# A change to a kernel

A Trainium2 kernel in raw Bass. Each change is traced through the code before it is run; then its result is given, and at the end why.

## The inputs

From the reference program:

~~~python
D_MODEL = 1024
BATCH = 1
SEQ = 512
DEPTH = 2
DEC_BATCH = 8
DEC_SEQ = 16
PAST_LEN = 512
CHUNK = 64
WINDOW = 128
N_WIN_CHUNKS = WINDOW // CHUNK
HEAD_DIM = 64
HEADS_A = 8
KV_HEADS_A = 2
GROUP = HEADS_A // KV_HEADS_A
SWA_SCALE = HEAD_DIM ** -0.5
HEADS_B = 8
Q_LORA = 384
KV_LORA = 128
NOPE_DIM = 64
ROPE_DIM = 32
V_DIM = 64
MLA_SCALE = (NOPE_DIM + ROPE_DIM) ** -0.5
ROPE_THETA = 10000.0
Q_BLOCK = 128
IN_SPLITS = (HEADS_A * HEAD_DIM, KV_HEADS_A * HEAD_DIM, KV_HEADS_A * HEAD_DIM, Q_LORA, KV_LORA, ROPE_DIM)
IN_W = sum(IN_SPLITS)
NUM_BUCKETS = 32
MAX_DIST = 128
D_FF = 2816
CONV_W = 3
ALPHA = (2 * DEPTH) ** 0.25
BETA = (8 * DEPTH) ** -0.25
LN_EPS = 1e-5
RMS_EPS = 1e-6
kernel_name = 'hybrid_swa_mla_convglu_stream_step'
f32 = jnp.float32
_drawn_inputs = setup_inputs
def setup_inputs(seed: int = 0) -> dict:
    key = jax.random.key(seed)
    ks = iter(jax.random.split(key, 32))
    def nrm(shape, scale):
        return jax.random.normal(next(ks), shape, f32) * scale
    L = DEPTH
    return {
        'x_prompt': nrm((BATCH, SEQ, D_MODEL), 1.0),
        'x_sample': nrm((DEC_BATCH, DEC_SEQ, D_MODEL), 1.0),
        'cache_swa_k': nrm((L, DEC_BATCH, WINDOW, KV_HEADS_A, HEAD_DIM), 1.0),
        'cache_swa_v': nrm((L, DEC_BATCH, WINDOW, KV_HEADS_A, HEAD_DIM), 1.0),
        'cache_mla_ckv': nrm((L, DEC_BATCH, PAST_LEN, KV_LORA), 1.0),
        'cache_mla_krope': nrm((L, DEC_BATCH, PAST_LEN, ROPE_DIM), 1.0),
        'state_conv': nrm((L, DEC_BATCH, CONV_W - 1, D_FF), 1.0),
        'rel_bias': nrm((NUM_BUCKETS, HEADS_A), 0.5),
        'w_in': nrm((L, D_MODEL, IN_W), D_MODEL ** -0.5),
        'attn_sinks': nrm((L, HEADS_A), 1.0),
        'q_norm': 1.0 + nrm((L, Q_LORA), 0.02),
        'w_uq': nrm((L, Q_LORA, HEADS_B, NOPE_DIM + ROPE_DIM), Q_LORA ** -0.5),
        'kv_norm': 1.0 + nrm((L, KV_LORA), 0.02),
        'w_uk': nrm((L, KV_LORA, HEADS_B, NOPE_DIM), KV_LORA ** -0.5),
        'w_uv': nrm((L, KV_LORA, HEADS_B, V_DIM), KV_LORA ** -0.5),
        'w_proj_a': nrm((L, HEADS_A * HEAD_DIM, D_MODEL), (HEADS_A * HEAD_DIM) ** -0.5),
        'w_proj_b': nrm((L, HEADS_B * V_DIM, D_MODEL), (HEADS_B * V_DIM) ** -0.5),
        'w_gate': nrm((L, D_MODEL, 2 * D_MODEL), D_MODEL ** -0.5),
        'b_gate': nrm((L, 2 * D_MODEL), 0.02),
        'w_out': nrm((L, D_MODEL, D_MODEL), D_MODEL ** -0.5 * BETA),
        'ln1_g': 1.0 + nrm((L, D_MODEL), 0.02),
        'ln1_b': nrm((L, D_MODEL), 0.02),
        'w_up': nrm((L, D_MODEL, 2 * D_FF), D_MODEL ** -0.5),
        'conv_w': nrm((L, CONV_W, D_FF), CONV_W ** -0.5),
        'conv_b': nrm((L, D_FF), 0.02),
        'w_down': nrm((L, D_FF, D_MODEL), D_FF ** -0.5 * BETA),
        'ln2_g': 1.0 + nrm((L, D_MODEL), 0.02),
        'ln2_b': nrm((L, D_MODEL), 0.02),
    }
def setup_inputs(seed=0):
    import zlib
    import numpy as np
    out = dict(_drawn_inputs(seed))
    spreads = {}
    factors = {'cache_mla_ckv': 2.826,
     'cache_mla_krope': 5.388,
     'rel_bias': 3.221,
     'attn_sinks': 8.0,
     'q_norm': 8.0,
     'kv_norm': 2.977,
     'b_gate': 8.0,
     'conv_b': 8.0}
    for name, (base, spread) in spreads.items():
        noise = np.random.default_rng([zlib.crc32(name.encode()), seed]).standard_normal(out[name].shape)
        drawn = base * np.exp(spread * noise) if base else spread * noise
        out[name] = __import__('jax').numpy.asarray(drawn.astype(out[name].dtype))
    for name, factor in factors.items():
        out[name] = (out[name] * factor).astype(out[name].dtype)
    return out
~~~

## The kernel

This version passes the check below. Parts that the changes do not touch are left out, as marked.

~~~python
from contextlib import ExitStack
import numpy as np
import concourse.bass as bass
from concourse import mybir
F32 = mybir.dt.float32
F32R = mybir.dt.float32r
ALU = mybir.AluOpType
ACT = mybir.ActivationFunctionType
AX = mybir.AxisListType.X
P = 128
DEPTH, D, SEQ, NREQ, TDEC, PAST, CHUNK, WINDOW = 2, 1024, 512, 8, 16, 512, 64, 128
TS = NREQ * TDEC
T = SEQ + TS
HT = T // 2
KD = D // P
HEADS, GROUPS, HD = 8, 2, 64
GH = HEADS // GROUPS
QL, KVL, ROPE, NOPE, VD = 384, 128, 32, 64, 64
KQ = QL // P
DFF, CW = 2816, 3
NF = DFF // P
F1, F2 = 12, 10
BUCKETS = 32
ALPHA = (2 * DEPTH) ** 0.25
SWA_SCALE = HD ** -0.5
MLA_SCALE = (NOPE + ROPE) ** -0.5
LN_EPS, RMS_EPS = 1e-5, 1e-6
NEG = -(2.0 ** 100)
NB = SEQ // P
WB = WINDOW + P
SKEYS = WINDOW + TDEC
BKEYS = PAST + TDEC
REL = 2 * P + WINDOW
PITCH = HEADS * REL
Z_W = [2048, 2048, 1024, 2048, 2048, 2048]
UQ_W = [1536, 1536]
GP_W = [(KD + KD // 2) * P] * 2
SLAB_W = (Z_W + UQ_W + GP_W * KD + [2048] * 4 + [2048] * F1 + [F1 * P] * KD + [2048] * F2 + [F2 * P] * KD)
NS = len(SLAB_W)
S_Z, S_UQ = 0, 6
S_GP = S_UQ + 2
S_OUT = S_GP + 2 * KD
# ... lines 43 to 48 left out
J_NOPE, J_ROPE, J_LAT, J_TOK = 13, 17, 21, 29
J_UV = 33
J_GP = J_UV + 4
J_OUT = J_GP + 4 * KD
J_UP1 = J_OUT + KD + 3
J_DN1 = J_UP1 + 2 * F1
J_UP2 = J_DN1 + KD
J_DN2 = J_UP2 + 2 * F2
NJ = J_DN2 + KD + 3
JC = 3
def before_norm(job0, k):
    return job0 + k + (k >= 2)
J_SHIFT, J_SUM, J_SQUARES = 2, KD + 1, KD + 2
USERS = ([(0, 1), (2, 3), (4, 4), (5, 6), (9, 10), (11, 12), (J_NOPE + 1, J_NOPE + 3), (J_ROPE + 1, J_ROPE + 3)]
         + [(J_GP + 2 * k, J_GP + 2 * k + 1) for k in range(2 * KD)]
         + [(before_norm(J_OUT, 2 * k), before_norm(J_OUT, 2 * k + 1)) for k in range(4)]
         + [(J_UP1 + 2 * k, J_UP1 + 2 * k + 1) for k in range(F1)] + [(J_DN1 + k,) * 2 for k in range(KD)]
         + [(J_UP2 + 2 * k, J_UP2 + 2 * k + 1) for k in range(F2)] + [(before_norm(J_DN2, k),) * 2 for k in range(KD)])
def half_slab(s, half):
    w = SLAB_W[s % NS]
    cut = KD * P if S_GP <= s < S_OUT else w // 2
    return slice(cut, w) if half else slice(0, cut)
V_CW, V_CB, V_BG = 0, CW * NF, (CW + 1) * NF
V_G1 = V_BG + 2 * KD
V_B1, V_G2, V_B2 = V_G1 + KD, V_G1 + 2 * KD, V_G1 + 3 * KD
V_QN = V_G1 + 4 * KD
V_KVN = V_QN + KQ
NV = V_KVN + 1
UNITS = [("Ap", i, g) for i in range(NB) for g in range(GROUPS)] + [("As", r, 0) for r in range(NREQ)]
# ... lines 78 to 82 left out
NU = len(UNITS)
BS_UNIT = [u for u, x in enumerate(UNITS) if x[0] == "Bs"]
AS_LAST = max(u for u, x in enumerate(UNITS) if x[0] == "As")
def build(nc, inp, out):
    ctx = ExitStack()
    with ctx:
        def sb(name, shape, dt=F32):
            return ctx.enter_context(nc.sbuf_tensor(name, shape, dt))
        x_hi = sb("x_hi", [P, KD, T], F32R)
        x_lo = sb("x_lo", [P, KD, T], F32R)
        w_raw = sb("w_raw", [P, 2, 2048])
        w_hi = sb("w_hi", [P, 2, 2048], F32R)
        w_lo = sb("w_lo", [P, 2, 2048], F32R)
        ident = sb("ident", [P, P])
        ones = sb("ones", [P, P])
        mask_q = sb("mask_q", [P, P])
# ... lines 99 to 114 left out
        def place(name, at, shape, dt=F32):
            size = int(np.prod(shape[1:]))
            used[0] = max(used[0], at + size)
            with ExitStack() as s:
                if at:
                    s.enter_context(nc.sbuf_tensor("below_" + name, [P, at], F32))
                return s.enter_context(nc.sbuf_tensor(name, shape, dt))
        TK = 5 * P
# ... lines 123 to 180 left out
        x_in = place("x_in", 16 * T, [P, KD, T])
        res = place("res", 16 * T, [P, KD, T])
# ... lines 183 to 188 left out
        EXT = 2 + SEQ + NREQ * (TDEC + 2)
        NC_ = EXT - 2
# ... lines 191 to 196 left out
        rel_sb = place("rel_sb", 0, [BUCKETS, HEADS * P])
        hot_sb = place("hot_sb", 2 * T, [BUCKETS, REL])
        tab_sb = place("tab_sb", 3 * T, [P, HEADS, REL])
        ctx.enter_context(nc.sbuf_tensor("arena", [P, used[0]], F32))
        ps = ctx.enter_context(nc.psum_tensor("ps", [P, 8, 512], F32))
        def sem(name):
            return ctx.enter_context(nc.semaphore(name))
        raw_loaded = [sem("raw_loaded0"), sem("raw_loaded1")]
        raw_free, whi_ready, wlo_ready = sem("raw_free"), sem("whi_ready"), sem("wlo_ready")
        job_done, job_taken = sem("job_done"), sem("job_taken")
        init_loaded, init_done = sem("init_loaded"), sem("init_done")
        table_done, table_stored, bias_loaded = sem("table_done"), sem("table_stored"), sem("bias_loaded")
        bias_tab, bias_masked = sem("bias_tab"), sem("bias_masked")
        par_loaded = sem("par_loaded")
        sinks_ready = sem("sinks_ready")
        sq_ready, rms_std, cq_scaled, cq_hi_ready, cq_lo_ready = (
            sem("sq_ready"), sem("rms_std"), sem("cq_scaled"), sem("cq_hi_ready"), sem("cq_lo_ready"))
        ckv_ready, kr_ready, qr_ready = sem("ckv_ready"), sem("kr_ready"), sem("qr_ready")
        bs_loaded = sem("bs_loaded")
        scores_done, peak_ready, exp_ready, probs_ready = (
# ... lines 217 to 223 left out
        added_d, added_sq, mean_ready, mean_sq, ln_std, centred, ln_scaled, xn_hi, xn_lo = (
            sem("added_d"), sem("added_sq"), sem("mean_ready"), sem("mean_sq"), sem("ln_std"), sem("centred"),
            sem("ln_scaled"), sem("xn_hi"), sem("xn_lo"))
        ext_ready, conv_ready, gelu_ready, fh_ready, fh_hi_ready, fh_lo_ready = (
            sem("ext_ready"), sem("conv_ready"), sem("gelu_ready"), sem("fh_ready"), sem("fh_hi_ready"),
            sem("fh_lo_ready"))
        ext_clear = sem("ext_clear")
        var_ready = sem("var_ready")
        stored, layer_done = sem("stored"), sem("layer_done")
        settled = sem("settled")
        y_ready = sem("y_ready")
        dve_chain = sem("dve_chain")
        N_STORE = 7
        N_PAR = 10
        table_dram = nc.dram_tensor("bias_table", (P * (PITCH + 1),), F32).ap()
        def halves(ap):
            return ap.rearrange("p (a n) -> p a n", a=2)
        def pair(n, parts=slice(0, P)):
            k = 2 * (n % 4)
            return ps[parts, k:k + 2, 0:HT]
        def flat(bank, n, parts=slice(0, P)):
            return ps[parts, bank:bank + 2, :].rearrange("p a n -> p (a n)")[:, 0:n]
        def settle(eng):
            eng.sem_inc(settled, 1)
        def turned_copy(u, half):
            kind, i, g = UNITS[u]
            b, bank = u % 2, 4 + half
# ... lines 251 to 264 left out
        def row(t, j):
            if isinstance(j, int):
                return t[:, j, :]
            return t[:, bass.ds(j, 1), :].rearrange("p a n -> p (a n)")
        def row4(t, j):
            if isinstance(j, int):
                return t[:, j]
            return t[:, bass.ds(j, 1)].rearrange("p a r n -> p (a r) n")
        block = ctx.enter_context(nc.Block())
        @block.sync
        def _(sp):
            for s in range(2):
                sp.dma_start(w_raw[:, s, 0:SLAB_W[s]], inp["slabs"][s, :, 0:SLAB_W[s]]).then_inc(raw_loaded[s], 16)
            sp.dma_start(x_in[:], inp["x_t"]).then_inc(init_loaded, 16)
            sp.dma_start(ident[:], inp["ident"]).then_inc(init_loaded, 16)
            sp.dma_start(ones[:], inp["ones"]).then_inc(init_loaded, 16)
            sp.dma_start(mask_q[:], inp["mask_q"]).then_inc(init_loaded, 16)
            sp.dma_start(rel_sb[:], inp["rel_bias"]).then_inc(init_loaded, 16)
            sp.dma_start(hot_sb[:], inp["hot"]).then_inc(init_loaded, 16)
            sp.wait_ge(bias_tab, 1)
            sp.dma_start(bass.AP(table_dram.tensor, 0, [[PITCH + 1, P], [1, PITCH]]),
                         tab_sb[:].rearrange("p h n -> p (h n)")).then_inc(table_stored, 16)
            sp.wait_ge(table_stored, 16)
            for h in range(HEADS):
                sp.dma_start(bias_s[h * TDEC:(h + 1) * TDEC, :],
                             bass.AP(table_dram.tensor, h * REL + P - 1, [[PITCH, TDEC], [1, SKEYS]])
                             ).then_inc(bias_loaded, 16)
            with sp.Fori(0, DEPTH) as layer:
                def load_slab(s, slab=None, first=None):
                    sp.wait_ge(raw_free, layer * NS + (s if slab is None else slab) + 1)
                    settle(sp)
                    w = SLAB_W[s % NS]
                    sp.dma_start(w_raw[:, s % 2, 0:w],
                                 inp["slabs"][bass.ds(layer * NS + (s if slab is None else slab), 1), :, 0:w]
                                 .rearrange("a p n -> p (a n)")).then_inc(raw_loaded[s % 2], 16)
                def load_loop(s0, n, per):
                    settle(sp)
                    with sp.Fori(0, n) as i:
                        for k in range(per):
                            load_slab(s0 + k, s0 + k + i * per)
                at = lambda name: inp[name][bass.ds(layer, 1)]
                sp.wait_ge(layer_done, layer + 1)
                settle(sp)
                sp.dma_start(vec[:], at("vec").rearrange("a p n -> p (a n)")).then_inc(par_loaded, 16)
                sp.dma_start(cos_t[:], inp["cos"]).then_inc(par_loaded, 16)
                sp.dma_start(sin_t[:], inp["sin"]).then_inc(par_loaded, 16)
                sp.dma_start(ukp[:], at("ukp").rearrange("a p h n -> p (a h) n")).then_inc(par_loaded, 16)
                sp.dma_start(bias_p[:], bass.AP(table_dram.tensor, P - 1, [[PITCH, P], [REL, HEADS], [1, WB]])
                             ).then_inc(bias_loaded, 16)
                sp.dma_start(uv[:], at("uv").rearrange("a p n -> p (a n)")).then_inc(par_loaded, 16)
                sp.dma_start(sink_p[:], at("sinks").rearrange("a p n -> p (a n)")).then_inc(par_loaded, 16)
                sp.dma_start(sink_s[:], at("sinks_s").rearrange("a p n -> p (a n)")).then_inc(par_loaded, 16)
                sp.dma_start(hist[:], at("hist").rearrange("a p f r c -> p (a f) r c")).then_inc(par_loaded, 16)
                for s in range(2, S_GP):
                    load_slab(s)
                sp.wait_ge(job_taken, layer * NJ + J_LAT + 2)
                settle(sp)
                sp.dma_start(kc_t[:], at("kc_t").rearrange("a p r n -> p (a r) n")).then_inc(par_loaded, 16)
                sp.dma_start(vc[:], at("vc").rearrange("a p r n -> p (a r) n")).then_inc(par_loaded, 16)
                sp.dma_start(out["kc_keep"][bass.ds(layer, 1)].rearrange("a p r n -> p (a r) n"),
                             at("kc_t").rearrange("a p r n -> p (a r) n")[:, :, TDEC:]).then_inc(stored, 16)
                sp.dma_start(out["vc_keep"][bass.ds(layer, 1)].rearrange("a p r n -> p (a r) n"),
                             at("vc").rearrange("a p r n -> p (a r) n")[TDEC:]).then_inc(stored, 16)
                load_slab(S_GP)
                load_slab(S_GP + 1)
                sp.wait_ge(job_taken, layer * NJ + J_VA + 2)
                settle(sp)
                sp.wait_ge(ckv_ready, layer + 1)
                settle(sp)
                sp.wait_ge(kr_ready, layer + 1)
                settle(sp)
                sp.dma_start(out["k"][bass.ds(layer, 1)].rearrange("a p n -> p (a n)"), k_t[:, SEQ - WINDOW:]
                             ).then_inc(stored, 16)
                sp.dma_start(out["v"][bass.ds(layer, 1)].rearrange("a p n -> p (a n)"), v_t[:, SEQ - WINDOW:]
                             ).then_inc(stored, 16)
                sp.dma_start(out["ckv"][bass.ds(layer, 1)].rearrange("a p n -> p (a n)"), ckv_t[:]).then_inc(stored, 16)
                sp.dma_start(out["kr"][bass.ds(layer, 1)].rearrange("a p n -> p (a n)"), kr_r[0:ROPE, :]
                             ).then_inc(stored, 16)
                for r in range(NREQ):
                    sp.wait_ge(scores_done, layer * NU + (AS_LAST if r == 0 else BS_UNIT[r - 1]) + 1)
# ... lines 345 to 359 left out
                load_loop(S_UP1, F1 // 2, 2)
                load_loop(S_DN1, KD // 2, 2)
                load_loop(S_UP2, F2 // 2, 2)
                load_loop(S_DN2, KD // 2, 2)
                load_slab(NS)
                load_slab(NS + 1)
                sp.wait_ge(ext_ready, layer * NF + NF)
                settle(sp)
                sp.dma_start(out["tail"][bass.ds(layer, 1)].rearrange("a p f n -> p (a f) n"), tail[:]).then_inc(stored, 16)
            sp.wait_ge(y_ready, KD)
            sp.dma_start(out["y_t"], res[:]).then_inc(stored, 16)
            sp.wait_ge(stored, 16 * (DEPTH * N_STORE + 1))
        @block.gpsimd
        def _(pool):
            pool.sem_inc(raw_free, 2)
            def low(s, slab, layer=0):
                for half in range(2):
                    c = half_slab(s, half)
                    pool.wait_ge(whi_ready, layer * (2 * NS) + slab * 2 + (half + 1))
                    pool.tensor_tensor(w_lo[:, s % 2, c], w_raw[:, s % 2, c],
                                       w_hi[:, s % 2, c].bitcast(F32), ALU.subtract).then_inc(wlo_ready, 1)
                pool.wait_ge(wlo_ready, layer * (2 * NS) + slab * 2 + 2)
                pool.sem_inc(raw_free, 1)
            low(0, 0)
            low(1, 1)
            with pool.Fori(0, DEPTH) as layer:
                def low_loop(s0, n):
                    with pool.Fori(0, n) as i:
                        for k in range(2):
                            low(s0 + k, s0 + k + i * 2, layer)
                def add_up(which, k):
                    base = (layer * 2 + which)
                    pool.wait_ge(shifted, base * KD + k + 1)
                    if k >= 2:
                        pool.wait_ge(added_d, base * (KD - 2) + k - 1)
                    pool.tensor_tensor(sum_d[:], res[:, 0, :] if k == 1 else sum_d[:], res[:, k, :], ALU.add
                                       ).then_inc(added_d, 1)
                    pool.wait_ge(sq_made, base * KD + k + 1)
                    if k >= 2:
                        pool.wait_ge(added_sq, base * (KD - 2) + k - 1)
                    pool.tensor_tensor(sum_sq[:], sq[:, 0, :] if k == 1 else sum_sq[:], sq[:, k % 2, :], ALU.add
                                       ).then_inc(added_sq, 1)
                for s in range(2, S_GP):
                    low(s, s, layer)
                low_loop(S_GP, KD)
                for k in range(3):
                    low(S_OUT + k, S_OUT + k, layer)
                add_up(0, 1)
                add_up(0, 2)
                low(S_OUT + 3, S_OUT + 3, layer)
                add_up(0, 3)
                add_up(0, 4)
                low(S_UP1, S_UP1, layer)
                add_up(0, 5)
                add_up(0, 6)
                low(S_UP1 + 1, S_UP1 + 1, layer)
                low_loop(S_UP1 + 2, F1 // 2 - 1)
                low_loop(S_DN1, KD // 2)
                low_loop(S_UP2, F2 // 2)
                for k in range(3):
                    low(S_DN2 + k, S_DN2 + k, layer)
                for k in range(1, KD - 1):
                    low(S_DN2 + k + 2, S_DN2 + k + 2, layer)
                    add_up(1, k)
                low(NS + 1, NS + 1, layer)
        @block.scalar
        def _(act):
            A = act.activation
            act.wait_ge(init_loaded, 96)
            for k in range(KD):
                A(x_hi[:, k, :], x_in[:, k, :], ACT.Copy).then_inc(xn_hi, 1)
            for s in range(2):
                act.wait_ge(raw_loaded[s], 16)
                for half in range(2):
                    c = half_slab(s, half)
                    A(w_hi[:, s, c], w_raw[:, s, c], ACT.Copy).then_inc(whi_ready, 1)
            with act.Fori(0, DEPTH) as layer:
                def high(s, i=0, per=0, jper=0, halves_=(0, 1)):
                    slab = s + i * per
                    for half in halves_:
                        act.wait_ge(raw_loaded[s % 2], layer * (NS * 8) + 8 * (slab - s % 2) + 16)
                        act.wait_ge(job_done, layer * NJ + (JC + USERS[s - 2][half] + 1) + i * jper)
                        c = half_slab(s, half)
                        A(w_hi[:, s % 2, c], w_raw[:, s % 2, c], ACT.Copy).then_inc(whi_ready, 1)
                def job(n):
                    act.wait_ge(job_done, layer * NJ + JC + n + 1)
                def taken(n):
                    act.wait_ge(job_taken, layer * NJ + n + 2)
# ... lines 448 to 458 left out
                for k in range(KQ):
                    act.wait_ge(cq_scaled, layer * KQ + k + 1)
                    A(cq_hi[:, k, :], cqz[:, k, :], ACT.Copy).then_inc(cq_hi_ready, 1)
                for s in range(5, S_GP + 2):
                    high(s)
# ... lines 464 to 489 left out
                def turned_half(u):
                    kind, i, g = UNITS[u]
                    b = u % 2
                    act.wait_ge(turned, layer * NU + u + 1)
                    if u >= 2:
                        act.wait_ge(out_done, layer * NU + u - 1)
                    A(*turned_copy(u, 0), ACT.Copy).then_inc(turned_act, 1)
                exps(0)
                exps(1)
# ... lines 499 to 503 left out
                for k in range(4):
                    if k == 0:
                        act.wait_ge(out_taken, layer * NU + NU)
                    A(ya_hi[:, k, :], y_a[:, k, :], ACT.Copy).then_inc(ya_hi_ready, 1)
                for k in range(4):
                    job(J_UV + k)
                    A(halves(yb_hi[:, k, :]), pair(J_UV + k), ACT.Copy).then_inc(yb_hi_ready, 1)
                def mix(j, ahead):
                    act.wait_ge(job_taken, layer * NJ + J_GP + 4 * j + 1)
                    act.wait_ge(job_done, layer * NJ + JC + J_GP + 4 * j + 1)
                    A(halves(gate_a[:]), pair(J_GP), ACT.Sigmoid, bias=vec[:, bass.ds(V_BG + j, 1)]
                      ).then_inc(gates_ready, 1)
                    ahead(0)
                    act.wait_ge(job_done, layer * NJ + JC + J_GP + 4 * j + 3)
                    A(halves(gate_b[:]), pair(J_GP + 2), ACT.Sigmoid, bias=vec[:, bass.ds(V_BG + KD + j, 1)]
                      ).then_inc(gates_ready, 1)
                    ahead(1)
                    act.wait_ge(mixed, layer * KD + j + 1)
                    A(row(h_hi, j), mix_a[:], ACT.Copy).then_inc(h_hi_ready, 1)
                with act.Fori(0, KD - 1) as j:
                    mix(j, lambda k: high(S_GP + 2 + k, j, 2, 4))
                mix(KD - 1, lambda k: high(S_OUT + k))
                def shift(which, job0):
                    act.wait_ge(job_done, layer * NJ + JC + job0 + J_SHIFT + 1)
                    A(halves(mean[:]), pair(job0 + J_SHIFT), ACT.Copy, scale=-1.0 / P).then_inc(shift_ready, 1)
                def square(which, k):
                    base = layer * 2 + which
                    act.wait_ge(shifted, base * KD + k + 1)
                    if k >= 2:
                        act.wait_ge(added_sq, base * (KD - 2) + max(k - 2, 1))
                    A(sq[:, k % 2, :], res[:, k, :], ACT.Square).then_inc(sq_made, 1)
                def norm(which, job0, v_beta, ahead):
                    base = layer * 2 + which
                    act.wait_ge(shifted, base * KD + KD)
                    act.wait_ge(job_done, layer * NJ + JC + job0 + J_SUM + 1)
                    A(halves(mean[:]), pair(job0 + J_SUM), ACT.Copy, scale=-1.0 / D).then_inc(mean_ready, 1)
                    act.wait_ge(mean_ready, base + 1)
                    act.wait_ge(added_sq, base * (KD - 2) + KD - 2)
# ... lines 542 to 560 left out
                def feed(j, k, jj, job0, n_first, ahead):
# ... lines 562 to 578 left out
                    act.wait_ge(fh_ready, layer * NF + j + 2)
                    A(row(hf_hi, jj), f_h[:], ACT.Copy).then_inc(fh_hi_ready, 1)
                def feed_half(f0, nf, s0, job0, after):
                    with act.Fori(0, nf // 2 - 1) as i:
                        for k in range(2):
                            feed(i * 2 + (f0 + k), k, i * 2 + k, job0 + 2 * k, job0, lambda k, h: high(s0 + 2 + k, i, 2, 4, h))
                    for k in range(2):
                        feed(f0 + nf - 2 + k, k, nf - 2 + k, job0 + 2 * k, job0, lambda k, h: high(after + k, halves_=h))
                def down_half(s0, after):
                    with act.Fori(0, KD // 2 - 1) as i:
                        for k in range(2):
                            high(s0 + 2 + k, i, 2, 2)
                    high(after)
                    high(after + 1)
# ... lines 593 to 607 left out
        def _(dve):
            chained = [0]
            def link(ins):
                chained[0] += 1
                ins.then_inc(dve_chain, 1)
                dve.wait_ge(dve_chain, chained[0])
            def restart():
                dve.sem_clear(dve_chain)
                chained[0] = 0
            TT, TSC, STT = dve.tensor_tensor, dve.tensor_scalar, dve.scalar_tensor_tensor
            dve.sem_inc(job_taken, 1)
            dve.sem_inc(layer_done, 1)
            dve.sem_inc(conv_ready, 1)
            dve.sem_inc(fh_ready, 1)
            for k in range(KD):
                dve.wait_ge(xn_hi, k + 1)
                TT(x_lo[:, k, :], x_in[:, k, :], x_hi[:, k, :].bitcast(F32), ALU.subtract).then_inc(xn_lo, 1)
            dve.wait_ge(table_done, 1)
            dve.tensor_copy(tab_sb[:], ps[:, :, 0:REL]).then_inc(bias_tab, 1)
            with dve.Fori(0, DEPTH) as layer:
                restart()
                def job(n):
                    dve.wait_ge(job_done, layer * NJ + JC + n + 1)
                def take(n, to, src=None):
                    job(n)
                    dve.tensor_copy(to, pair(n) if src is None else src).then_inc(job_taken, 1)
                dve.wait_ge(bias_loaded, layer * 16 + 16 * (HEADS + 1))
                dve.memset(bias_p[0:CHUNK, :, WB - CHUNK:], NEG).then_inc(bias_masked, 1)
                dve.memset(bias_p[CHUNK:, :, 0:CHUNK], NEG).then_inc(bias_masked, 1)
                dve.wait_ge(par_loaded, layer * (16 * N_PAR) + 16 * (N_PAR - 2))
                TSC(nsink_p[:], sink_p[:], -1.0, None, ALU.mult).then_inc(sinks_ready, 1)
                TSC(nsink_s[:], sink_s[:], -1.0, None, ALU.mult).then_inc(sinks_ready, 1)
# ... lines 640 to 649 left out
                ins.then_inc(kr_ready, 1)
                def take_queries(n, to, streams):
                    job(n)
                    src = pair(n)
                    dve.tensor_copy(to[:, 0:HT], src[:, 0, :])
                    dve.tensor_copy(to[:, HT:SEQ], src[:, 1, 0:SEQ - HT])
                    src = src[:, 1, SEQ - HT:]
                    dve.tensor_copy(streams, src.rearrange("p (c r t) -> p c r t", c=streams.shape[1], t=TDEC)
                                    ).then_inc(job_taken, 1)
                def streams_a(t):
                    return q_a[:, :, SEQ:].rearrange("p c (r t n) -> p c r t n", r=2, t=GH)[:, :, :, t, :]
# ... lines 661 to 671 left out
                for k in range(KQ):
                    dve.wait_ge(cq_hi_ready, layer * KQ + k + 1)
                    TT(cq_lo[:, k, :], cqz[:, k, :], cq_hi[:, k, :].bitcast(F32), ALU.subtract).then_inc(cq_lo_ready, 1)
                dve.wait_ge(cq_lo_ready, layer * KQ + KQ)
                for t in range(2):
# ... lines 677 to 681 left out
                for k in range(2):
                    job(J_ROPE + 2 * k)
                    TT(halves(cqz[:, 0, :]), pair(J_ROPE + 2 * k), halves(cos_t[:]), ALU.mult).then_inc(job_taken, 1)
                    job(J_ROPE + 2 * k + 1)
                    TT(halves(cqz[:, 1, :]), pair(J_ROPE + 2 * k + 1), halves(sin_t[:]), ALU.mult).then_inc(job_taken, 1)
                    dve.wait_ge(job_taken, layer * NJ + J_ROPE + 2 * k + 3)
                    link(TT(q_r[:, k, :], cqz[:, 0, :], cqz[:, 1, :], ALU.add))
                    for q in range(4):
# ... lines 690 to 700 left out
                def peaks(u):
# ... lines 702 to 706 left out
                    if kind == "Ap":
# ... lines 708 to 712 left out
                        link(STT(st_nm[:, b, :], st_mx[:, b, :], -1.0, nsink_p[:, g * GH:(g + 1) * GH], ALU.mult, ALU.min))
                        TT(st_d[:, b, :], st_nm[:, b, :], sink_p[:, g * GH:(g + 1) * GH], ALU.add).then_inc(peak_ready, 1)
                    elif kind == "As":
                        pr = probs[:, b, 0:SKEYS]
                        link(STT(pr, ps[:, 2 * b, 0:SKEYS], SWA_SCALE, bias_s[:], ALU.mult, ALU.add))
                        link(dve.tensor_reduce(st_mx[:, b, 0:1], pr, AX, ALU.max))
                        link(STT(st_nm[:, b, 0:1], st_mx[:, b, 0:1], -1.0, nsink_s[:], ALU.mult, ALU.min))
                        TT(st_d[:, b, 0:1], st_nm[:, b, 0:1], sink_s[:], ALU.add).then_inc(peak_ready, 1)
                    else:
                        if kind == "Bp":
# ... lines 723 to 741 left out
                def turned_half(u):
                    dve.wait_ge(turned, layer * NU + u + 1)
                    if u >= 2:
                        dve.wait_ge(out_done, layer * NU + u - 1)
                    dve.tensor_copy(*turned_copy(u, 1)).then_inc(turned_dve, 1)
# ... lines 747 to 797 left out
                def residual(n, k, j, n_loop):
                    dve.wait_ge(job_done, layer * NJ + JC + n_loop + j + 1)
                    r = row(res, j)
                    STT(halves(r), halves(row(x_hi, j).bitcast(F32)), ALPHA, pair(n + k), ALU.mult, ALU.add
                        ).then_inc(job_taken, 1)
                    dve.wait_ge(job_taken, layer * NJ + n_loop + j + 2)
                    STT(r, row(x_lo, j).bitcast(F32), ALPHA, r, ALU.mult, ALU.add).then_inc(res_ready, 1)
                def take_shift(which, job0):
                    base = layer * 2 + which
                    dve.wait_ge(job_taken, layer * NJ + job0 + J_SHIFT + 1)
                    dve.wait_ge(shift_ready, base + 1)
                    dve.sem_inc(job_taken, 1)
                    for k in range(2):
                        TT(res[:, k, :], res[:, k, :], mean[:], ALU.add).then_inc(shifted, 1)
                def last_sum(which, n, k):
                    job(n)
                    TT(halves(res[:, k, :]), pair(n), halves(res[:, k, :]), ALU.add).then_inc(shifted, 1)
                    dve.wait_ge(shifted, (layer * 2 + which) * KD + k + 1)
                    dve.sem_inc(job_taken, 1)
                def norm(which, job0, v_gain, v_beta):
                    base = layer * 2 + which
                    def centre(k):
                        TT(res[:, k, :], res[:, k, :], mean[:], ALU.add).then_inc(centred, 1)
                    def low(k):
                        dve.wait_ge(xn_hi, base * KD + (KD + k + 1))
                        STT(x_lo[:, k, :], res[:, k, :], vec[:, v_beta + k:v_beta + k + 1], x_hi[:, k, :].bitcast(F32),
                            ALU.add, ALU.subtract).then_inc(xn_lo, 1)
                    dve.wait_ge(mean_ready, base + 1)
                    dve.sem_inc(job_taken, 1)
# ... lines 827 to 864 left out
                def feed(j, jj, job0, n_first):
# ... lines 866 to 882 left out
                    dve.wait_ge(fh_hi_ready, layer * NF + j + 1)
                    TT(row(hf_lo, jj), f_h[:], row(hf_hi, jj).bitcast(F32), ALU.subtract).then_inc(fh_lo_ready, 1)
                    dve.wait_ge(fh_lo_ready, layer * NF + j + 1)
                def feed_half(f0, nf, job0):
                    settle(dve)
                    with dve.Fori(0, nf // 2) as i:
                        restart()
                        for k in range(2):
                            feed(i * 2 + (f0 + k), i * 2 + k, job0 + 2 * k, job0)
# ... lines 892 to 911 left out
                            take_shift(1, J_DN2)
                    else:
                        link(TT(r, r, mean[:], ALU.add))
                        last_sum(1, n, k)
                restart()
                norm(1, J_DN2, V_G2, V_B2)
                dve.wait_ge(xn_lo, layer * (2 * KD) + 3 * KD)
                dve.wait_ge(stored, layer * (16 * N_STORE) + 16 * N_STORE)
                dve.sem_inc(layer_done, 1)
            dve.wait_ge(xn_lo, KD + DEPTH * 2 * KD)
            for k in range(KD):
                TT(res[:, k, :], x_hi[:, k, :].bitcast(F32), x_lo[:, k, :].bitcast(F32), ALU.add).then_inc(y_ready, 1)
        @block.tensor
        def _(pe):
            MM = pe.matmul
            pe.sem_inc(job_done, JC)
            pe.wait_ge(init_loaded, 96)
            for h in range(HEADS):
                ins = MM(ps[:, h, 0:REL], rel_sb[:, h * P:(h + 1) * P], hot_sb[:], start=True, stop=True)
            ins.then_inc(table_done, 1)
            pe.wait_ge(bias_tab, 1)
            with pe.Fori(0, DEPTH) as layer:
                def start_job(n, i=0, per=0):
                    if n >= 4:
                        pe.wait_ge(job_taken, layer * NJ + (n - 3 + 1) + i * per)
                    else:
                        pe.wait_ge(job_taken, layer * NJ + 1)
                def weights(s, half, i=0, sper=0):
                    pe.wait_ge(whi_ready, layer * (2 * NS) + (2 * s + half + 1) + i * (2 * sper))
                    pe.wait_ge(wlo_ready, layer * (2 * NS) + (2 * s + half + 1) + i * (2 * sper))
                def dense(n, s, tile0, tiles, hi, lo, part=None, i=0, jper=0, sper=0, ready=None):
                    start_job(n, i, jper)
# ... lines 944 to 958 left out
                def full(n, lhs, rhs, first=True, last=True, out_=None):
                    out_ = pair(n) if out_ is None else out_
                    for a in range(2):
                        ins = MM(out_[:, a, :], lhs, rhs[:, a * HT:(a + 1) * HT], start=first, stop=last)
                    return ins
                def four(n, s, before):
                    for k in range(4):
                        start_job(n + k)
                    for t in range(KD):
                        pe.wait_ge(xn_lo, before + t + 1)
                        for j in range(4):
                            slot = j // 2
# ... lines 971 to 980 left out
                                ins.then_inc(job_done, 1)
                def z(n, s, tile0, part):
                    dense(n, s, tile0, KD, x_hi, x_lo, part)
                four(0, 0, layer * (2 * KD))
                z(4, 2, 0, 2)
                z(5, 3, 0, 0)
                z(6, 3, KD, 1)
                for n, tiles in ((J_SCQ, range(KQ)), (J_SCKV, [KQ])):
                    start_job(n)
                    pe.wait_ge(sq_ready, layer * (KQ + 1) + tiles[-1] + 1)
                    for k in tiles:
                        ins = full(n, ones[:], cq_sq[:, k, :], k == tiles[0], k == tiles[-1])
                    ins.then_inc(job_done, 1)
                z(9, 4, 0, 0)
                z(10, 4, KD, 1)
                z(11, 5, 0, 0)
                z(12, 5, KD, 1)
                pe.wait_ge(cq_lo_ready, layer * KQ + KQ)
                for k in range(4):
                    dense(J_NOPE + k, S_UQ, KQ * k, KQ, cq_hi, cq_lo, {0: 0, 2: 1}.get(k))
                for k in range(4):
                    dense(J_ROPE + k, S_UQ + 1, KQ * k, KQ, cq_hi, cq_lo, {0: 0, 2: 1}.get(k))
                pe.wait_ge(par_loaded, layer * (16 * N_PAR) + 16 * (N_PAR - 2))
                for h in range(HEADS):
                    n = J_LAT + h
                    start_job(n)
                    if h % 2 == 0:
                        pe.wait_ge(job_taken, layer * NJ + J_NOPE + h // 2 + 2)
                    full(n, ukp[:, h, :], q_nope[:, h // 2, :]).then_inc(job_done, 1)
                pe.wait_ge(ckv_ready, layer + 1)
# ... lines 1011 to 1023 left out
                def scores(u):
                    kind, i, g = UNITS[u]
                    b = u % 2
                    bank = 2 * b
                    if u >= 2:
                        pe.wait_ge(probs_ready, layer * NU + u - 1)
                    if kind == "Ap":
                        gp = slice(g * HD, (g + 1) * HD)
                        n = P if i == 0 else WB
                        k0 = (i + 1) * P - n
                        sc = ps[:, bank:bank + 2, :]
                        for t in range(GH):
                            ins = MM(sc[:, t // 2, (t % 2) * WB:(t % 2) * WB + n], q_a[gp, t, i * P:(i + 1) * P],
                                     k_t[gp, k0:k0 + n], start=True, stop=True)
                    elif kind == "As":
                        settle(pe)
                        s0 = SEQ + i * TDEC
                        for gg in range(GROUPS):
                            gp = slice(gg * HD, (gg + 1) * HD)
                            lhs = q_a[gp, i // 2, SEQ + (i % 2) * GH * TDEC:SEQ + (i % 2 + 1) * GH * TDEC]
                            MM(ps[gp, bank, 0:WINDOW], lhs, kc_t[gp, i, :], start=True, stop=True)
                            ins = MM(ps[gp, bank, WINDOW:SKEYS], lhs, k_t[gp, s0:s0 + TDEC], start=True, stop=True)
                    elif kind == "Bp":
                        n = (i + 1) * P
                        for k in range(2):
                            h = 2 * g + k
                            hp = slice(32 * (h % 4), 32 * (h % 4) + 32)
                            sc = ps[:, bank + k, 0:n]
                            MM(sc, q_lat[:, h, i * P:(i + 1) * P], ckv_t[:, 0:n], start=True, stop=False)
                            MM(sc[:, n - CHUNK:], mask_q[:], ones[:, 0:CHUNK], start=False, stop=False)
                            ins = MM(sc, q_r[hp, h // 4, i * P:(i + 1) * P], kr_r[hp, 0:n], start=False, stop=True)
                    else:
                        s0 = SEQ + i * TDEC
                        pe.wait_ge(bs_loaded, layer * (48 * NREQ) + 48 * (i + 1))
                        for to, lat, rot in ((ps[:, bank, 0:PAST], ckvc_t[:], krc_t[:]),
                                             (ps[:, bank + 1, 0:TDEC], ckv_t[:, s0:s0 + TDEC], kr_r[0:ROPE, s0:s0 + TDEC])):
                            MM(to, q_lat[:, i, SEQ:], lat, start=True, stop=False)
                            ins = MM(to, q_rs[:, i, :, :].rearrange("p h n -> p (h n)"), rot, start=False, stop=True)
                    ins.then_inc(scores_done, 1)
                def turn(u):
# ... lines 1064 to 1069 left out
                    pr = probs[:, b, :]
                    def tr(half, c, src, n=P):
                        return pe.transpose(ps[0:n, 4 + half, c:c + P], src, ident[:])
                    if kind == "Ap":
# ... lines 1074 to 1113 left out
                    else:
                        for k in range(PAST // P):
                            MM(o[:, 0:P], ckvc[:, i % 2, k * P:(k + 1) * P], pt[:, k * P:(k + 1) * P],
                               start=k == 0, stop=False)
                        ins = MM(o[:, 0:P], ckv_new[:, i, :], pt[0:TDEC, PAST:PAST + P], start=False, stop=True)
                    ins.then_inc(out_done, 1)
                pe.wait_ge(job_taken, layer * NJ + J_UV + 1)
                pe.wait_ge(kr_ready, layer + 1)
                pe.wait_ge(qr_ready, layer * 2 + 2)
                pe.wait_ge(par_loaded, layer * (16 * N_PAR) + 16 * N_PAR)
                scores(0)
                scores(1)
                for u in range(NU):
                    turn(u)
                    if u + 2 < NU:
                        scores(u + 2)
                    values(u)
                pe.wait_ge(out_taken, layer * NU + NU)
                for k in range(4):
# ... lines 1133 to 1152 left out
                def sums(which, job0, k):
                    base = layer * 2 + which
                    if k == 1:
                        start_job(job0 + J_SHIFT)
                        pe.wait_ge(first_ready, base + 1)
                        full(job0 + J_SHIFT, ones[:], res[:, 0, :]).then_inc(job_done, 1)
                    if k == KD - 1:
                        for n, added, rest, made, last in (
# ... lines 1161 to 1165 left out
                            pe.wait_ge(made, base * KD + KD)
                            full(n, ones[:], last, False, True).then_inc(job_done, 1)
                for k in range(KD):
                    dense(before_norm(J_OUT, k), S_OUT + k // 2, (k % 2) * KD, KD, h_hi, h_lo, k % 2,
                          ready=(lambda t: pe.wait_ge(h_lo_ready, layer * KD + t + 1)) if k == 0 else None)
                    sums(0, J_OUT, k)
                def up_half(s0, job0, n):
                    settle(pe)
                    with pe.Fori(0, n) as i:
                        for k in range(2):
                            g = dict(i=i, jper=4, sper=2)
                            dense(job0 + 2 * k, s0 + k, 0, KD, x_hi, x_lo, 0, **g)
                            dense(job0 + 2 * k + 1, s0 + k, KD, KD, x_hi, x_lo, 1, **g)
                def rows(t, f0):
                    pe.wait_ge(fh_lo_ready, layer * NF + (f0 + t + 1))
                def down_half(s0, job0, nf):
                    settle(pe)
                    with pe.Fori(0, 2) as i:
                        for k in range(4):
                            dense(job0 + k, s0 + k, 0, nf, hf_hi, hf_lo, 2, i=i, jper=4, sper=4,
                                  ready=(lambda t: rows(t, 0)) if k == 0 else None)
# ... lines 1187 to 1194 left out
def tiles_of(w, cols):
    w = w[:, cols]
    return w.reshape(w.shape[0] // P, P, w.shape[1]).transpose(1, 0, 2).reshape(P, -1)
# ... lines 1198 to 1209 left out
    def slab(*parts):
        x = np.concatenate(parts, 1)
        out.append(np.concatenate([x, np.zeros((P, 2048 - x.shape[1]), x.dtype)], 1))
# ... lines 1213 to 1231 left out
def rows_of(v):
    return v.reshape(-1, P).T
def constants():
    f = np.float32
    pos = np.concatenate([np.arange(SEQ), np.tile(PAST + np.arange(TDEC), NREQ)]).astype(f)
    half = ROPE // 2
# ... lines 1238 to 1248 left out
    hot = (np.arange(BUCKETS)[:, None] == bucket[None, :]).astype(f)
    mask_q = np.zeros((P, P), f)
    mask_q[0, :CHUNK] = NEG
    return {
        "cos": np.tile(np.concatenate([cos, cos]), (4, 1)), "sin": np.tile(np.concatenate([-sin, sin]), (4, 1)),
        "hot": hot, "mask_q": mask_q, "ident": np.eye(P, dtype=f), "ones": np.ones((P, P), f),
    }
OUTS = {
# ... lines 1257 to 1260 left out
def kernel(x_prompt, x_sample, cache_swa_k, cache_swa_v, cache_mla_ckv, cache_mla_krope, state_conv,
# ... lines 1262 to 1266 left out
    L = range(DEPTH)
# ... lines 1268 to 1293 left out
    inp = {k[3:]: nc.dram_tensor(k, v.shape, mybir.dt.from_np(v.dtype), kind="ExternalInput").ap()
           for k, v in arrays.items()}
    out = {k: nc.dram_tensor("out_" + k, v, F32, kind="ExternalOutput").ap() for k, v in OUTS.items()}
# ... lines 1297 to 1304 left out
    def window(keep, new):
        new = new[:, WINDOW:].reshape(DEPTH, NREQ, TDEC, P)
        return np.concatenate([keep, new], 2).reshape(DEPTH, NREQ, WINDOW, GROUPS, HD)
# ... lines 1308 to 1313 left out
~~~

## The check

Each version is built for the chip and then run in the instruction-level simulator with its race detector on. The run must end, and the outputs must be finite and agree with the reference within bounds. A version can fail by a data race, a semaphore race, a deadlock, NaN or inf, wrong values, a read of memory that it has not written, or a refusal by the build. The simulator fills memory that was never written with NaN and refuses most reads of bytes that still belong to an earlier tile. The race detector takes semaphore waits and drains, with what follows from them, as order. Queue order serves between TensorE's matmuls and transposes, except in the row-tile case below; on another engine it does not order a compute instruction's write after an earlier compute instruction's read, whatever the distance. It also counts as data races, when nothing orders them, two engines on one PSUM bank and 32-partition quadrant, reads included; two matmuls from different row tiles of one tiling mode into one bank and quadrant; and two Pool instructions in which different Q7 cores both read or both write the same 16 partitions, the cores being counted from each operand's start partition. A wait on an engine's compute instruction covers its earlier compute instructions. Most reads of SBUF or PSUM bytes last written under another tensor's name are refused, padding included.

## Change 1, to the kernel above

~~~diff
--- before.py
+++ after.py
@@ -59,7 +59,7 @@
 def before_norm(job0, k):
     return job0 + k + (k >= 2)
 J_SHIFT, J_SUM, J_SQUARES = 2, KD + 1, KD + 2
-USERS = ([(0, 1), (2, 3), (4, 4), (5, 6), (9, 10), (11, 12), (J_NOPE + 1, J_NOPE + 3), (J_ROPE + 1, J_ROPE + 3)]
+USERS = ([(0, 1), (2, 3), (4, 4), (5, 6), (9, 10), (11, 12), (J_NOPE + 3,) * 2, (J_ROPE + 3,) * 2]
          + [(J_GP + 2 * k, J_GP + 2 * k + 1) for k in range(2 * KD)]
          + [(before_norm(J_OUT, 2 * k), before_norm(J_OUT, 2 * k + 1)) for k in range(4)]
          + [(J_UP1 + 2 * k, J_UP1 + 2 * k + 1) for k in range(F1)] + [(J_DN1 + k,) * 2 for k in range(KD)]
@@ -204,7 +204,8 @@
         raw_loaded = [sem("raw_loaded0"), sem("raw_loaded1")]
         raw_free, whi_ready, wlo_ready = sem("raw_free"), sem("whi_ready"), sem("wlo_ready")
         job_done, job_taken = sem("job_done"), sem("job_taken")
-        init_loaded, init_done = sem("init_loaded"), sem("init_done")
+        table_loaded, consts_loaded = sem("table_loaded"), sem("consts_loaded")
+        x_loaded = [sem("x_loaded%d" % k) for k in range(KD // 2)]
         table_done, table_stored, bias_loaded = sem("table_done"), sem("table_stored"), sem("bias_loaded")
         bias_tab, bias_masked = sem("bias_tab"), sem("bias_masked")
         par_loaded = sem("par_loaded")
@@ -231,7 +232,7 @@
         var_ready = sem("var_ready")
         stored, layer_done = sem("stored"), sem("layer_done")
         settled = sem("settled")
-        y_ready = sem("y_ready")
+        y_ready, y_stored = sem("y_ready"), sem("y_stored")
         dve_chain = sem("dve_chain")
         N_STORE = 7
         N_PAR = 10
@@ -273,14 +274,14 @@
         block = ctx.enter_context(nc.Block())
         @block.sync
         def _(sp):
-            for s in range(2):
-                sp.dma_start(w_raw[:, s, 0:SLAB_W[s]], inp["slabs"][s, :, 0:SLAB_W[s]]).then_inc(raw_loaded[s], 16)
-            sp.dma_start(x_in[:], inp["x_t"]).then_inc(init_loaded, 16)
-            sp.dma_start(ident[:], inp["ident"]).then_inc(init_loaded, 16)
-            sp.dma_start(ones[:], inp["ones"]).then_inc(init_loaded, 16)
-            sp.dma_start(mask_q[:], inp["mask_q"]).then_inc(init_loaded, 16)
-            sp.dma_start(rel_sb[:], inp["rel_bias"]).then_inc(init_loaded, 16)
-            sp.dma_start(hot_sb[:], inp["hot"]).then_inc(init_loaded, 16)
+            sp.dma_start(rel_sb[:], inp["rel_bias"]).then_inc(table_loaded, 16)
+            sp.dma_start(hot_sb[:], inp["hot"]).then_inc(table_loaded, 16)
+            for k in range(KD // 2):
+                sp.dma_start(x_in[:, 2 * k:2 * k + 2, :], inp["x_t"][:, 2 * k:2 * k + 2, :]).then_inc(x_loaded[k], 16)
+                if k < 2:
+                    sp.dma_start(w_raw[:, k, 0:SLAB_W[k]], inp["slabs"][k, :, 0:SLAB_W[k]]).then_inc(raw_loaded[k], 16)
+            for to, name in ((ident, "ident"), (ones, "ones"), (mask_q, "mask_q")):
+                sp.dma_start(to[:], inp[name]).then_inc(consts_loaded, 16)
             sp.wait_ge(bias_tab, 1)
             sp.dma_start(bass.AP(table_dram.tensor, 0, [[PITCH + 1, P], [1, PITCH]]),
                          tab_sb[:].rearrange("p h n -> p (h n)")).then_inc(table_stored, 16)
@@ -304,6 +305,7 @@
                             load_slab(s0 + k, s0 + k + i * per)
                 at = lambda name: inp[name][bass.ds(layer, 1)]
                 sp.wait_ge(layer_done, layer + 1)
+                sp.wait_ge(xn_lo, layer * (2 * KD) + KD)
                 settle(sp)
                 sp.dma_start(vec[:], at("vec").rearrange("a p n -> p (a n)")).then_inc(par_loaded, 16)
                 sp.dma_start(cos_t[:], inp["cos"]).then_inc(par_loaded, 16)
@@ -315,7 +317,7 @@
                 sp.dma_start(sink_p[:], at("sinks").rearrange("a p n -> p (a n)")).then_inc(par_loaded, 16)
                 sp.dma_start(sink_s[:], at("sinks_s").rearrange("a p n -> p (a n)")).then_inc(par_loaded, 16)
                 sp.dma_start(hist[:], at("hist").rearrange("a p f r c -> p (a f) r c")).then_inc(par_loaded, 16)
-                for s in range(2, S_GP):
+                for s in range(2, S_GP + 2):
                     load_slab(s)
                 sp.wait_ge(job_taken, layer * NJ + J_LAT + 2)
                 settle(sp)
@@ -325,8 +327,6 @@
                              at("kc_t").rearrange("a p r n -> p (a r) n")[:, :, TDEC:]).then_inc(stored, 16)
                 sp.dma_start(out["vc_keep"][bass.ds(layer, 1)].rearrange("a p r n -> p (a r) n"),
                              at("vc").rearrange("a p r n -> p (a r) n")[TDEC:]).then_inc(stored, 16)
-                load_slab(S_GP)
-                load_slab(S_GP + 1)
                 sp.wait_ge(job_taken, layer * NJ + J_VA + 2)
                 settle(sp)
                 sp.wait_ge(ckv_ready, layer + 1)
@@ -366,9 +366,11 @@
                 sp.wait_ge(ext_ready, layer * NF + NF)
                 settle(sp)
                 sp.dma_start(out["tail"][bass.ds(layer, 1)].rearrange("a p f n -> p (a f) n"), tail[:]).then_inc(stored, 16)
-            sp.wait_ge(y_ready, KD)
-            sp.dma_start(out["y_t"], res[:]).then_inc(stored, 16)
-            sp.wait_ge(stored, 16 * (DEPTH * N_STORE + 1))
+            for k in range(KD):
+                sp.wait_ge(y_ready, k + 1)
+                sp.dma_start(out["y_t"][:, k, :], res[:, k, :]).then_inc(y_stored, 16)
+            sp.wait_ge(y_stored, 16 * KD)
+            sp.wait_ge(stored, 16 * DEPTH * N_STORE)
         @block.gpsimd
         def _(pool):
             pool.sem_inc(raw_free, 2)
@@ -422,17 +424,22 @@
                     low(S_DN2 + k + 2, S_DN2 + k + 2, layer)
                     add_up(1, k)
                 low(NS + 1, NS + 1, layer)
+            for k in range(KD):
+                pool.wait_ge(xn_lo, KD + (DEPTH * 2 - 1) * KD + k + 1)
+                pool.tensor_tensor(res[:, k, :], x_hi[:, k, :].bitcast(F32), x_lo[:, k, :].bitcast(F32), ALU.add
+                                   ).then_inc(y_ready, 1)
         @block.scalar
         def _(act):
             A = act.activation
-            act.wait_ge(init_loaded, 96)
             for k in range(KD):
+                act.wait_ge(x_loaded[k // 2], 16)
                 A(x_hi[:, k, :], x_in[:, k, :], ACT.Copy).then_inc(xn_hi, 1)
-            for s in range(2):
-                act.wait_ge(raw_loaded[s], 16)
-                for half in range(2):
-                    c = half_slab(s, half)
-                    A(w_hi[:, s, c], w_raw[:, s, c], ACT.Copy).then_inc(whi_ready, 1)
+                if k in (1, 3):
+                    s = k // 2
+                    act.wait_ge(raw_loaded[s], 16)
+                    for half in range(2):
+                        c = half_slab(s, half)
+                        A(w_hi[:, s, c], w_raw[:, s, c], ACT.Copy).then_inc(whi_ready, 1)
             with act.Fori(0, DEPTH) as layer:
                 def high(s, i=0, per=0, jper=0, halves_=(0, 1)):
                     slab = s + i * per
@@ -619,11 +626,11 @@
             dve.sem_inc(layer_done, 1)
             dve.sem_inc(conv_ready, 1)
             dve.sem_inc(fh_ready, 1)
+            dve.wait_ge(table_done, 1)
+            dve.tensor_copy(tab_sb[:], ps[:, :, 0:REL]).then_inc(bias_tab, 1)
             for k in range(KD):
                 dve.wait_ge(xn_hi, k + 1)
                 TT(x_lo[:, k, :], x_in[:, k, :], x_hi[:, k, :].bitcast(F32), ALU.subtract).then_inc(xn_lo, 1)
-            dve.wait_ge(table_done, 1)
-            dve.tensor_copy(tab_sb[:], ps[:, :, 0:REL]).then_inc(bias_tab, 1)
             with dve.Fori(0, DEPTH) as layer:
                 restart()
                 def job(n):
@@ -918,14 +925,11 @@
                 dve.wait_ge(xn_lo, layer * (2 * KD) + 3 * KD)
                 dve.wait_ge(stored, layer * (16 * N_STORE) + 16 * N_STORE)
                 dve.sem_inc(layer_done, 1)
-            dve.wait_ge(xn_lo, KD + DEPTH * 2 * KD)
-            for k in range(KD):
-                TT(res[:, k, :], x_hi[:, k, :].bitcast(F32), x_lo[:, k, :].bitcast(F32), ALU.add).then_inc(y_ready, 1)
         @block.tensor
         def _(pe):
             MM = pe.matmul
             pe.sem_inc(job_done, JC)
-            pe.wait_ge(init_loaded, 96)
+            pe.wait_ge(table_loaded, 32)
             for h in range(HEADS):
                 ins = MM(ps[:, h, 0:REL], rel_sb[:, h * P:(h + 1) * P], hot_sb[:], start=True, stop=True)
             ins.then_inc(table_done, 1)
@@ -987,6 +991,7 @@
                 z(6, 3, KD, 1)
                 for n, tiles in ((J_SCQ, range(KQ)), (J_SCKV, [KQ])):
                     start_job(n)
+                    pe.wait_ge(consts_loaded, 48)
                     pe.wait_ge(sq_ready, layer * (KQ + 1) + tiles[-1] + 1)
                     for k in tiles:
                         ins = full(n, ones[:], cq_sq[:, k, :], k == tiles[0], k == tiles[-1])
@@ -1036,6 +1041,8 @@
                             ins = MM(sc[:, t // 2, (t % 2) * WB:(t % 2) * WB + n], q_a[gp, t, i * P:(i + 1) * P],
                                      k_t[gp, k0:k0 + n], start=True, stop=True)
                     elif kind == "As":
+                        if i == 0:
+                            pe.wait_ge(par_loaded, layer * (16 * N_PAR) + 16 * N_PAR)
                         settle(pe)
                         s0 = SEQ + i * TDEC
                         for gg in range(GROUPS):
@@ -1120,7 +1127,6 @@
                 pe.wait_ge(job_taken, layer * NJ + J_UV + 1)
                 pe.wait_ge(kr_ready, layer + 1)
                 pe.wait_ge(qr_ready, layer * 2 + 2)
-                pe.wait_ge(par_loaded, layer * (16 * N_PAR) + 16 * N_PAR)
                 scores(0)
                 scores(1)
                 for u in range(NU):
~~~

### Trace

1. The hunks, in order.
 - `USERS` entries 6 and 7 (slabs 8 and 9) wait for `J_NOPE + 3` and `J_ROPE + 3` on both halves.
 - `init_loaded` and `init_done` give way to `table_loaded`, `consts_loaded` and four `x_loaded`. `y_stored` is added.
 - The SP prologue loads `rel_sb` and `hot_sb` first, then `x_in` in four pieces mixed with slabs 0 and 1, then the three constants.
 - SP gains a wait on `xn_lo` at the head of each layer.
 - Slabs 8 and 9 are loaded before the `J_LAT + 2` wait, not after it.
 - The `y_t` store is split into eight, counted on `y_stored`. The final `stored` wait drops to 224.
 - The final x_hi + x_lo sum moves from DVE to Pool.
 - The ACT prologue interleaves the `x_hi` and `w_hi` copies.
 - DVE copies `tab_sb` before it makes `x_lo`.
 - PE waits for `table_loaded` 32 at the start and for `consts_loaded` 48 before J_SCQ.
 - PE's full `par_loaded` wait moves to the first `As` unit.

2. Slab 8 over slab 6. `half_slab(8, 0)` cuts at `KD * P` = 1024. Slab 6 holds four jobs of 384 columns, so job J_NOPE+2 reads 768..1151. Half 0 of slab 8 therefore overlaps that job, and a wait for J_NOPE+1 alone would be too weak once the load comes early. With both halves on J_NOPE+3, `high(8)` waits for job_done ≥ layer*NJ + 3 + 16 + 1, after all four readers. Slab 9 over slab 7 is the same with J_ROPE+3. Pool's `w_lo` write follows `whi_ready`, so it inherits that order.

3. Can the early load overwrite `w_raw` while it is read? `load_slab(8)` waits for raw_free ≥ layer*NS + 9. Layer 0 starts at 2 and Pool adds one per slab, so 9 means slabs 0..6 are lowered. Pool increments only after `wlo_ready`, and its subtract waited for ACT's `whi_ready`. Both readers of slab 6 are done. Slab 9 needs 10, so slab 7 is done. For `raw_loaded[0]`, slab 8 expects 8*8 + 16 = 80, which is loads 0, 2, 4, 6 and 8. Load 8 cannot be in flight before load 6 was waited on, so no mixed count arises.

4. Could SP now block before `kc_t`? It waits for the lowering of slab 7. ACT's `high(7)` needs jobs 11 and 12, and PE reaches these without `kc_t` or `vc`. The later wait on J_LAT+2 (J_LAT = 21) is further down anyway. ACT's `high(9)` already had J_ROPE+3 on its second half, ahead of the same later work, so ACT gains no later dependence there. No cycle is found.

5. Initial table. PE's eight matmuls read only `rel_sb` and `hot_sb`: two DMAs, 32. DVE waits for `table_done`, copies all eight banks and raises `bias_tab`. PE still waits for `bias_tab` before the loop, so job 0 cannot touch a bank under that copy. `tab_sb` begins at 1920 words and ends at 4992; `x_in` occupies 10240..15359, so the reordered DVE instructions do not collide.

6. `x_in` pieces. ACT waits for `x_loaded[k // 2]` 16 before tile k: k = 0 and 1 use piece 0, k = 4 piece 2, k = 7 piece 3. Each semaphore has one DMA. DVE reads `x_in` after `xn_hi` k+1, which carries that wait. At k = 1 ACT converts slab 0, at k = 3 slab 1; `whi_ready` still counts slab 0's two halves, then slab 1's two.

7. What did the old order of `bias_tab` protect? It came after all `x_lo` subtracts, so SP's wait on it also covered the reads of `x_in`. `layer_done` is raised to 1 at DVE's start and covers nothing. Several placements are left out, so a parameter buffer could share bytes with `x_in`. The added line `sp.wait_ge(xn_lo, layer * (2 * KD) + KD)` requires 8 in layer 0, all subtracts. In layer 1 it requires 24 = 8 + 16, exactly what layer 0 leaves.
 The `bias_s` DMAs precede that wait. But `bias_s` is loaded once and used in both layers, while `res`, at the same place as `x_in`, is rewritten in layer 0; it cannot lie there.

8. DVE's own writes after its reads of `x_in`: its first writes in the loop follow `bias_loaded` ≥ 144, which needs the `bias_p` DMA, issued after SP's `xn_lo` wait. That chain supplies the order a queue does not. ACT and PE: `four` waits for xn_lo 1..8 before finishing any job, and `high(2)` waits for job 0. Lines 448 to 458 are left out; no job result exists before the eight subtracts are finished. Writes over `tab_sb` by later work of DVE are behind the same `bias_loaded` wait, thus behind `table_stored`.

9. Constants. `ones` is first read at J_SCQ, behind `consts_loaded` 48 = three DMAs. `ident` in `tr`, `mask_q` in `Bp` and `ones` in `sums` come later on PE. No printed line of another engine reads them.

10. `par_loaded`. The count 160 per layer comprises eight early loads plus `kc_t` and `vc`. The eight early ones have their own wait at 128 before `ukp`. The last two are issued after J_LAT+2, behind that PE wait, so 128 stays unambiguous. Units 0..7 are `Ap`: the printed scores read `q_a` and `k_t`. Unit 8 is `("As", 0, 0)`; `scores(8)` is called at u = 6, and the wait sits before its first `kc_t` read. `values(8)` and `turn(8)` come after it, so `vc` is covered as well. The interior of `values` for `Ap` is left out; a cached sample tensor has no place in a prompt unit. Bytes of `kc_t` cannot be shared with buffers live across units 0..5, since `kc_t` then stays live into the `As` units.

11. Pool's final sum. In layer 1's second norm `xn_lo` starts at 32. Pool waits for 8 + 24 + k + 1: 33 at k = 0, 37 at k = 4, 40 at k = 7, the total. Does the write to `res[:, k]` race with a reader? DVE's `low(k)` reads it and increments `xn_lo`; that instruction first waited for `xn_hi`, so ACT's use for `x_hi` is finished. Pool's old reads in `add_up` are behind `added_d` and `added_sq`, waited on by PE and ACT before the norm. Part of `norm` is left out, but `centre` and `low` each touch only tile k, so Pool on tile 0 beside DVE on tile 1 shares no bytes. `x_hi` and `x_lo` are in SBUF, legal for Pool. All operands start at partition 0, so each Q7 core keeps its own partitions. The add is the same fp32 one.

12. Does Pool reach it? Its last `low(NS + 1, ...)` was already required in layer 1. SP waits for `y_ready` k+1 per tile, stores `res` under its own name, then waits for 128 on `y_stored`. `stored` gets 7 per layer: 2*7*16 = 224, matching the final wait, and DVE's layer waits of 112 and 224 are unchanged. Semaphores rise by five net; the exact total is not printed in full.

13. Weighing. No step leaves an open fault. The riskiest new accesses are the parameter loads over a possibly shared `x_in`, closed by the `xn_lo` wait at layer head, and slab 8's half 0 over job J_NOPE+2, closed by the new `USERS` entry. What remains is the unprinted interior of `norm`, `values` and lines 448 to 458. The forecast is a pass.

Verdict before the run: it passes the check (chance of passing: 88 in 100).

### Result

The version passed the check.

## Why change 1 passed

A near version failed with a data race:

~~~text
RaceCondition: Single-core race (core 0)
WRITE(w_hi) without proper synchronization with prior op READ(w_hi) which is PE instruction #584, but this WRITE is only synchronized with PE instructions through #580.
Prior Instruction I-5181 :  PE Matmult out=[dt.float32@ps_set+3584:[[4096, 128], [1, 320]]] in=[dt.float32r@cq_lo_set+320:[[1920, 128], [1, 320]], dt.float32r@w_hi_set+768:[[4096, 128], [1, 128]]] start_tensor_calc=False stop_tensor_calc=False tile_size=(128, 128) tile_position=(0, 0) 
[cut]
~~~

From that version to this one:

~~~diff
--- before.py
+++ after.py
@@ -60,5 +60,5 @@
     return job0 + k + (k >= 2)
 J_SHIFT, J_SUM, J_SQUARES = 2, KD + 1, KD + 2
-USERS = ([(0, 1), (2, 3), (4, 4), (5, 6), (9, 10), (11, 12), (J_NOPE + 1, J_NOPE + 3), (J_ROPE + 1, J_ROPE + 3)]
+USERS = ([(0, 1), (2, 3), (4, 4), (5, 6), (9, 10), (11, 12), (J_NOPE + 3,) * 2, (J_ROPE + 3,) * 2]
          + [(J_GP + 2 * k, J_GP + 2 * k + 1) for k in range(2 * KD)]
          + [(before_norm(J_OUT, 2 * k), before_norm(J_OUT, 2 * k + 1)) for k in range(4)]
@@ -233,5 +233,5 @@
         stored, layer_done = sem("stored"), sem("layer_done")
         settled = sem("settled")
-        y_ready = sem("y_ready")
+        y_ready, y_stored = sem("y_ready"), sem("y_stored")
         dve_chain = sem("dve_chain")
         N_STORE = 7
@@ -369,6 +369,7 @@
             for k in range(KD):
                 sp.wait_ge(y_ready, k + 1)
-                sp.dma_start(out["y_t"][:, k, :], res[:, k, :]).then_inc(stored, 16)
-            sp.wait_ge(stored, 16 * (DEPTH * N_STORE + KD))
+                sp.dma_start(out["y_t"][:, k, :], res[:, k, :]).then_inc(y_stored, 16)
+            sp.wait_ge(y_stored, 16 * KD)
+            sp.wait_ge(stored, 16 * DEPTH * N_STORE)
         @block.gpsimd
         def _(pool):
~~~

The weak place is the early load of slab 8. `for s in range(2, S_GP + 2)` now issues it before `sp.wait_ge(job_taken, layer * NJ + J_LAT + 2)`. In the kernel before change 1 that wait stood first: `job_taken` starts at 1, so 23 in layer 0 means jobs 0 to 21 were taken. ACT saw `raw_loaded` only after that, so slab 6's users were long finished.

`raw_free` protects `w_raw`; it does not cover the matmuls that read slab 6 in `w_hi`. `w_hi` needs a wait on the matmuls, and that is `USERS`. Slab 8's half 0 covers columns 0 to 1023, while slab 6's job J_NOPE + 2 reads 768 to 1151.

The near version kept `(J_NOPE + 1, J_NOPE + 3)`. Its message names a PE read of `w_hi_set+768`, 128 columns, with `cq_lo`, into `ps_set+3584`. That is bank 7, which fits job 15 = J_NOPE + 2, whose `pair` is banks 6 and 7. The writer is not printed in full; it is likely ACT's `high(8)` half 0. `(J_NOPE + 3,) * 2` makes both halves wait for job 16. The entry for slab 9 over slab 7 has the same shape; its failure alone was not run.

The rule comes from the message and the check's text: a write on another engine must be ordered by a wait after the last overlapping read.

On a chip. No chip run of this version is shown, and a pass in the simulator leaves that open.

The trace in hindsight. The forecast was right. Step 2 decided it: columns 0 to 1023 against 768 to 1151, with job_done at layer*NJ + 20. Step 3 correctly keeps `w_raw` apart through `raw_free` 9 and 10. Step 8 leans on left-out lines for when `four` finishes its jobs and for ACT's 448 to 458; step 7 infers the place of `bias_s`, and step 10 guesses at the `Ap` branch of `values`. Step 11 rests partly on the unprinted part of `norm`. The pass settles these doubts for the simulator only.

To carry over. When a weight load is moved ahead of a wait, check the converted copy as well as the raw buffer: for each half-slab written, find the last job whose columns overlap it, especially where consecutive slabs in one slot are cut differently.
